# A change to a kernel

A Trainium2 kernel in raw Bass. Each change is traced through the code before it is run; then its result is given, and at the end why.

## The inputs

From the reference program:

~~~python
D_MODEL = 1024
BATCH = 1
SEQ = 256
DEPTH = 2
DEC_BATCH = 8
DEC_SEQ = 8
PAST_LEN = 1024
PAGE_SIZE = 128
N_A = DEPTH // 2
N_B = DEPTH - N_A
GLA_HEADS = 4
GLA_DK = D_MODEL // 2
GLA_DV = D_MODEL
GLA_DKH = GLA_DK // GLA_HEADS
GLA_DVH = GLA_DV // GLA_HEADS
GLA_GATE_RANK = 16
GLA_GATE_TAU = 16.0
GLA_CHUNK = 64
GLA_IN = 2 * GLA_DK + 2 * GLA_DV + GLA_GATE_RANK
FOX_HEADS = 8
FOX_HD = D_MODEL // FOX_HEADS
FOX_DIM = FOX_HEADS * FOX_HD
FOX_BLOCK_Q = 128
FOX_BF_MIN = 2.0
FOX_BF_MAX = 12.0
KV_OUT = 2 * FOX_DIM + FOX_HEADS
N_EXPERTS = 64
TOP_K = 8
N_GROUPS = 8
TOPK_GROUPS = 4
D_EXPERT = 256
D_SHARED = 256
ROUTED_SCALE = 2.5
EXPERT_BLOCK = 128
DEEPNORM_ALPHA = (2 * DEPTH) ** 0.25
DEEPNORM_BETA = (8 * DEPTH) ** -0.25
LN_EPS = 1e-5
RMS_EPS = 1e-6
kernel_name = 'yoco_gla_fox_moe_decoder_step'
~~~

The reference program's inputs, by name, type and shape:

~~~text
x_prompt: float32 [1, 256, 1024]
x_sample: float32 [8, 8, 1024]
c_prompt: float32 [1, 1024]
c_sample: float32 [8, 1024]
state_gla: float32 [1, 8, 4, 128, 256]
cache_k: float32 [80, 128, 8, 128]
cache_v: float32 [80, 128, 8, 128]
cache_logf: float32 [80, 128, 8]
page_table: int32 [8, 8]
gla_w_in: float32 [1, 1024, 3088]
gla_w_a2: float32 [1, 16, 512]
gla_b_a: float32 [1, 512]
gla_norm_g: float32 [1, 256]
gla_w_o: float32 [1, 1024, 1024]
kv_w_mod: float32 [1024, 2048]
kv_b_mod: float32 [2048]
kv_w: float32 [1024, 2056]
fox_b_f: float32 [8]
fox_w_q: float32 [1, 1024, 1024]
fox_w_o: float32 [1, 1024, 1024]
ada_w: float32 [2, 1024, 6144]
ada_b: float32 [2, 6144]
ln_g: float32 [2, 2, 1024]
ln_b: float32 [2, 2, 1024]
router_w: float32 [2, 1024, 64]
router_bias: float32 [2, 64]
exp_w_gate: float32 [2, 64, 1024, 256]
exp_w_up: float32 [2, 64, 1024, 256]
exp_w_down: float32 [2, 64, 256, 1024]
sh_w_gate: float32 [2, 1024, 256]
sh_w_up: float32 [2, 1024, 256]
sh_w_down: float32 [2, 256, 1024]
~~~

## The kernel

This version passes the check below. Parts that the changes do not touch are left out, as marked.

~~~python
from contextlib import ExitStack
import concourse.bass as bass
import numpy as np
from concourse import mybir
F32 = mybir.dt.float32
I32 = mybir.dt.int32
ALU = mybir.AluOpType
ACT = mybir.ActivationFunctionType
AX = mybir.AxisListType.X
ds = bass.ds
P = 128
D = 1024
# ... lines 13 to 19 stand in the diff
ST = 2
GH, GK, GV, RANK, CHUNK = 4, 128, 256, 16, 64
# ... lines 22 to 24 left out
PAGES, PAGE = 8, 128
PAST = PAGES * PAGE
CTX = PAST + DT
NE, TOPK, NG, TOPG, FE = 64, 8, 8, 4, 256
CAP = 64
BLOCKS = TOK // CAP
# ... lines 31 to 36 left out
ROUTED = 2.5
NOBODY = 1 << 13
# ... lines 39 to 53 left out
    def __init__(self, sem, name, banks, jobs, fixed={}):
        self.banks, self.at, self.so_far = banks, {}, {}
        counts, turns = [0] * len(banks), 0
        for job in jobs:
# ... lines 58 to 65 left out
    def bank(self, job):
        return self.banks[self.at[job][1]]
    def wait_free(self, eng, job):
        n, k = self.at[job]
        if n:
            eng.wait_ge(self.free[k], n)
    def wait_full(self, eng, job):
        n, k = self.at[job]
        eng.wait_ge(self.full[k], n + 1)
    def is_full(self, job):
        return self.full[self.at[job][1]]
    def is_free(self, job):
        return self.free[self.at[job][1]]
    def wait_freed(self, eng, job):
        n, k = self.at[job]
        eng.wait_ge(self.free[k], n + 1)
# ... lines 82 to 87 left out
        self.eng, self.sem, self.base, self.n = eng, sem, 0, 0
    def do(self, ins):
        ins.then_inc(self.sem, 1)
        self.n += 1
    def settle(self):
        self.eng.wait_ge(self.sem, self.base + self.n)
    def run(self, ins):
        self.do(ins)
        self.settle()
class WeightRing:
    def __init__(self):
        self.pos, self.loads, self.owner, self.items = 0, [0] * UNITS, [None] * UNITS, {}
    def take(self, key, units, freed_by, loads=1):
        if self.pos + units > UNITS:
            self.pos = 0
        u = self.pos
        self.pos = (u + units) % UNITS
        waits = {}
        for k in range(u, u + units):
            for s, n in self.owner[k] or ():
                waits[s.name] = (s, max(n, waits.get(s.name, (s, 0))[1]))
            self.owner[k] = freed_by if isinstance(freed_by, list) else [freed_by]
        self.loads[u] += loads
        self.items[key] = (u, self.loads[u], list(waits.values()))
    def at(self, unit):
        self.pos = unit
SMALL_LOADS = 6
Y_STORED = [[(l + 1) * len(range(s, NE, 3)) for s in range(3)] for l in range(2)]
# ... lines 116 to 149 left out
def hybrid_trunk_step(nc, W, O):
    ctx = ExitStack()
    sems = {}
    def sem(name):
        if name not in sems:
            sems[name] = ctx.enter_context(nc.semaphore(name))
        return sems[name]
    def sb(name, shape, dt=F32):
        return ctx.enter_context(nc.sbuf_tensor(name, shape, dt))
    def scratch(name, shape, dt=F32):
        return nc.dram_tensor(name, shape, dt)
    def dram(ap, offset, dims):
# ... lines 162 to 169 stand in the diff
        x = sb("x", [P, 3, D])
        u = sb("u", [P, 3, D])
        uT = sb("uT", [P, KT, TOK])
        mscale = sb("mscale", [P, 2, D])
        mshift = sb("mshift", [P, 2, D])
        mgate = sb("mgate", [P, 2, D])
        ln = sb("ln", [P, 2, D])
        work = sb("work", [P, 12200])
# ... lines 178 to 184 stand in the diff
        after8 = sb("after8", [64, 64])
        group64 = sb("group64", [P, 2])
        group8 = sb("group8", [64, 8])
# ... lines 188 to 195 stand in the diff
        ada_bias = sb("ada_bias", [P, 4, P])
# ... lines 197 to 202 left out
        b_f = sb("b_f", [P, FH])
# ... lines 204 to 210 stand in the diff
        stat = sb("stat", [P, 64])
        moment = sb("moment", [P, 3, 4])
        psum = [ctx.enter_context(nc.psum_tensor(f"bank{i}", [P, 512], F32)) for i in range(8)]
        cursor = [0]
        def carve(n, *shape):
            v = work[:, cursor[0]:cursor[0] + n]
            cursor[0] += n
            assert cursor[0] <= 12200, cursor[0]
            if len(shape) == 2:
                return v.rearrange("p (a b) -> p a b", a=shape[0], b=shape[1])
            if len(shape) == 3:
                return v.rearrange("p (a b c) -> p a b c", a=shape[0], b=shape[1], c=shape[2])
            return v
# ... lines 224 to 228 left out
        qz_all = carve(GH * 576)
# ... lines 230 to 249 left out
        v = u
# ... lines 251 to 257 stand in the diff
        hs = carve(3 * P, 3, P)
        hT = carve(3 * P, 3, P)
# ... lines 260 to 266 stand in the diff
        wgt = carve(3 * NE, 3, NE)
        wanted = carve(TOK)[0:NE, :]
# ... lines 269 to 271 left out
        flat_s, flat_h = (m[:, :, :].rearrange("p a b -> p (a b)") for m in (mscale, mshift))
# ... lines 273 to 280 stand in the diff
        sh_up = mgate[:, :, :].rearrange("p a (j n) -> p (a j) n", n=FE)
# ... lines 282 to 292 stand in the diff
        qT = carve(FH * TOK, FH, TOK)
# ... lines 294 to 319 left out
        def tile_rows(t):
            return TILES[t][1]
# ... lines 322 to 325 left out
        def state_of(t):
# ... lines 327 to 336 stand in the diff
            fox_act += ["exp_ready"] * (g >= 1) + ["p_exp_ready"] + ["pt_act"] * (2 * (g >= 1))
# ... lines 338 to 365 left out
        def wait(eng, event, n):
            eng.wait_ge(sem(owner_of[event]), counts[event][n - 1])
        def signal(event):
            s_name = owner_of[event]
            assert events[s_name][signalled[s_name]] == event, (event, signalled[s_name])
            signalled[s_name] += 1
            return sem(s_name)
        plan_jobs = [("suf", n) for n in range(2)]
# ... lines 374 to 383 stand in the diff
        stages = ["gla", "gla_o", "moe0", "kv", "fox", "moe1"]
# ... lines 385 to 394 left out
        def last_use(ring_of_banks, job):
            n, k = ring_of_banks.at[job]
            return (ring_of_banks.full[k], n + 1)
        wr = WeightRing()
        h_full, y_full = sem("h_full"), sem("y_full")
        kt_full, fo_full = sem("kt_full"), sem("fo_full")
        def plan():
# ... lines 402 to 419 left out
            def moe(l):
                wr.at(0)
                for e in range(NE):
# ... lines 423 to 432 stand in the diff
                wr.take(("w_q", j), 2, last_use(lin, ("w_q", 4 * j + 3)))
# ... lines 434 to 601 left out
        def _(pool):
            run = Steps(pool, sem("pool_step"))
            def triangle(out, compare, base, pattern, cm, fill=0.0):
                run.run(pool.affine_select(out=out, in_=out, pattern=pattern, compare_op=compare, fill=fill,
                                           base=base, channel_multiplier=cm))
# ... lines 607 to 622 left out
            pool.nop().then_inc(sem("rows_placed"), 1)
            pool.wait_ge(sem("page_col_loaded"), 16)
            pool.indirect_dma_start(
# ... lines 626 to 632 stand in the diff
# ... lines 633 to 635 left out
            run.do(pool.memset(qz_all[:, :], 0.0))
# ... lines 637 to 643 stand in the diff
                triangle(blocks, ALU.is_ge, 0, [[-w, size], [0, w]], 1)
# ... lines 645 to 653 left out
            triangle(causal[:, :], ALU.is_ge, 0, [[-1, P]], 1, NEG)
# ... lines 655 to 672 stand in the diff
# ... lines 673 to 677 left out
            pool.memset(qz_all[:, :], 0.0).then_inc(sem("qz_cleared"), 1)
# ... lines 679 to 683 left out
            def gather(s, landed):
                pool.sem_inc(sem("pool_passed"), 1)
                pool.indirect_dma_start(
# ... lines 687 to 735 stand in the diff
                        out=xg[:, 1, :], out_offset=None, in_=u_d,
                        in_offset=bass.IndirectOffsetOnAxis(ap=xi[:, 1:2], axis=0),
                        bounds_check=2 * TOK - 1, oob_is_err=False).then_inc(sem(f"over_xg{l}"), 16)
# ... lines 739 to 741 left out
            def overflow(l):
                def body(j):
# ... lines 744 to 758 stand in the diff
# ... lines 759 to 764 left out
            pool.nop().then_inc(sem("fox_cleared"), 1)
# ... lines 766 to 802 left out
        def _(act):
# ... lines 804 to 911 left out
            for t in range(3):
# ... lines 913 to 928 left out
                if t < ST:
                    diag = qz64.rearrange("p h (g s) -> p h g s", s=192)[:, :, :, 0:64]
                    src = bank3.rearrange("p h (g j) -> p h g j", g=2)
                else:
                    act.wait_ge(sem("qz_cleared"), 1)
# ... lines 934 to 939 stand in the diff
# ... lines 940 to 974 left out
            def moe_front(l):
                stage = f"moe{l}"
# ... lines 977 to 983 stand in the diff
# ... lines 984 to 988 left out
                wait(act, "router_full", l + 1)
# ... lines 990 to 997 stand in the diff
                if step == 0:
                    wait(act, "sh_gu_full", n)
                    for cols, gate, _ in shared_pieces(t):
                        ins = act.activation(h_sh[0:r, cols], gate, ACT.Silu)
                    ins.then_inc(signal("sh_silu"), 1)
                elif step == 1:
                    wait(act, "sh_turned", n)
                    act.copy(hT_sh[:, :, 0:r], psum[7][:, 0:2 * P].rearrange("p (f n) -> p f n", f=2)[:, :, 0:r])\
                       .then_inc(signal("sh_hT_ready"), 1)
                else:
                    wait(act, "sh_down_full", n)
                    act.copy(ysh[0:r, t, 0:512], psum[6][0:r, :])
                    act.copy(ysh[0:r, t, 512:1024], psum[7][0:r, :] if t < ST else psum[6][64:P, :])\
                       .then_inc(signal("sh_out"), 1)
            def experts(l):
                base = l * NE
                def y_out(e, s, n_stored):
# ... lines 1015 to 1021 stand in the diff
                    act.wait_ge(h_full, e + (base + 1))
                    act.activation(sil[:, s, :], psum[s][:, 0:P], ACT.Silu).then_inc(sem("sil_ready"), 1)
# ... lines 1024 to 1030 left out
                with act.Fori(1, SHARED_FROM) as i:
# ... lines 1032 to 1038 stand in the diff
                    for s in range(3):
# ... lines 1040 to 1052 left out
            def load_over_weights(l, j):
                col = act.value_load(ov_idx[0:1, ds(j, 1)], min_val=0, max_val=1023)
                with act.If(col < 512):
                    e = act.value_load(ov_e[0:1, ds(j, 1)], min_val=0, max_val=NE - 1)
                    act.dma_start(ring[:, 3:6, :].rearrange("p a n -> p (a n)"),
                                  W["exp_w"][l, ds(e, 1)].rearrange("o p n -> p (o n)")).then_inc(sem(f"over_w{l}"), 16)
                with act.Else():
                    act.nop()
            def overflow(l):
                done = sem(f"act_over{l}")
                def body(j):
# ... lines 1064 to 1087 stand in the diff
            std_tile(1, 1)
# ... lines 1089 to 1188 left out
            load_norm(1, 0)
# ... lines 1190 to 1196 stand in the diff
                act.dma_start(O["y_prompt"][0, t * P:(t + 1) * P, :], x[:, t, :]).then_inc(sem("y_out"), 16)
# ... lines 1198 to 1204 left out
        def _(dve):
            run = Steps(dve, sem("dve_step"))
            stt, tt, ts = dve.scalar_tensor_tensor, dve.tensor_tensor, dve.tensor_scalar
            def side(m, t):
                return m[0:tile_rows(t), 0 if t < ST else 1, :]
# ... lines 1210 to 1264 left out
            def normed_tile(n, t, last=False):
                r = tile_rows(t)
                scaled_tile(n, t, x[0:r, t, :], (ln[0:r, 0, :], ln[0:r, 1, :]), True if last else None)\
                    .then_inc(sem("ln_done"), 1)
# ... lines 1269 to 1385 left out
            def by_tile(a):
                return a.rearrange("p (t e) -> p t e", t=3)
            def choose(l):
# ... lines 1389 to 1416 left out
                tt(sel[:, :, :], by_tile(beaten), by_tile(allowed), ALU.not_equal).then_inc(signal("chosen"), 1)
            def list_rows(steps, out, to, rounds=range(CAP // 8)):
# ... lines 1419 to 1422 left out
                if CAP // 8 - 1 not in rounds:
# ... lines 1424 to 1441 stand in the diff
                index_rows(run, slice(0, NE), psum[turn.bank(job)][:, 0:NE])
# ... lines 1443 to 1452 stand in the diff
                run.run(tt(ov_row, ov_row, ov_code[:, :], ALU.mult))
                for n in range(OVER_LIST // 8):
                    run.run(dve.max(out=ov_top[0:1, 8 * n:8 * n + 8], in_=ov_row))
                    run.run(dve.match_replace(out=ov_row, in_to_replace=ov_top[0:1, 8 * n:8 * n + 8],
                                              in_values=ov_row, imm_value=0.0))
# ... lines 1458 to 1490 stand in the diff
                    dve.wait_ge(sem("xT_full"), e + (base + 1))
                    dve.tensor_copy(xT[:, s, :], psum[3 + s][:, :]).then_inc(sem("xT_ready"), 1)
                def rows_wanted(e, s):
# ... lines 1494 to 1500 stand in the diff
                    for cols, _, up in shared_pieces(t):
                        ins = tt(h_sh[0:r, cols], h_sh[0:r, cols], up, ALU.mult)
                    ins.then_inc(signal("sh_hidden"), 1)
                def list_rest(b, n):
                    last = list_rows(run, ov_listed, ov_tab[:, b, :, :], range(n, n + 2))
                    if last is not None:
                        run.run(last)
                def keep(t):
                    r = tile_rows(t)
                    run.run(stt(u[0:r, t, :], side(mgate, t), 1.0, ysh[0:r, t, :], ALU.add, ALU.mult))
# ... lines 1511 to 1519 stand in the diff
                        rows_turned(e + 1, (s + 1) % 3)
                    if not first:
                        rows_returned(e - 1, (s + 2) % 3)
# ... lines 1523 to 1533 left out
                for e in range(15, 60):
                    if e % 3 == 0 and shared_step(e // 3)[0] == 0:
# ... lines 1536 to 1547 stand in the diff
                        dve.nop().then_inc(signal("over_listed"), 1)
                    elif e in (50, 51) and l == 0:
                        fold_norm(1, 2, e - 50)
                    elif e > 56:
                        if e == 57:
                            dve.wait_ge(sem("gate_loaded"), 16 * 4 * (2 * l + 2))
                            wait(dve, "sh_out", 3 * l + 3)
                        keep(e - 57)
                for e in range(60, 64):
                    one(e, e % 3, fetch=(e < 61), turn_next=(e < 63))
                    if e == NE - 2:
                        wait(dve, "over_turned", l + 1)
                        index_rows(run, slice(NE, BLOCKS * NE), psum[6][:, 0:(BLOCKS - 1) * NE])
                        dve.nop().then_inc(signal("over_placed"), 1)
                rows_returned(NE - 1, 0)
# ... lines 1563 to 1569 stand in the diff
                    dve.wait_ge(sem(f"over_pe{l}"), j * 4 + 3)
                    dve.tensor_copy(hT[:, 1, :], psum[1][:, 2 * P:3 * P]).then_inc(done, 1)
                over_blocks(dve, body)
# ... lines 1573 to 1602 stand in the diff
                        normed_tile(2 * l + 1, t, last=True)
                    else:
                        modulated_tile(2 * l + 1, t)
                if mod is not None:
                    for t in range(3):
                        normed_tile(2 * l + 1, t)
                    dve.wait_ge(sem("ln_done"), 3 * (2 * l + 1) + 3)
# ... lines 1610 to 1752 left out
        def _(pe):
# ... lines 1754 to 1950 left out
            def moe_front(l):
# ... lines 1952 to 1965 left out
                route(2).then_inc(signal("router_full"), 1)
                wait(pe, "chosen", l + 1)
                for t, (t0, r) in enumerate(TILES):
                    ins = pe.transpose(psum[6][0:NE, t0:t0 + r], sel[0:r, t, :], ident[0:r, 0:r])
# ... lines 1970 to 1982 stand in the diff
                pe.transpose(psum[turn.bank(job)][:, 0:NE], tab2.rearrange("e h r -> e (h r)"), ident[0:NE, 0:NE])\
                    .then_inc(turn.is_full(job), 1)
            def shared_part(l, step, t):
# ... lines 1986 to 1992 stand in the diff
# ... lines 1993 to 1997 left out
                    ins.then_inc(signal("sh_gu_full"), 1)
# ... lines 1999 to 2039 left out
                        pe.wait_ge(sem("y_ready"), e + (base - 2))
                    turn_rows(s, sem("xT_full"))
                def one(e, s, i, fresh=False, last=False):
                    pe.wait_ge(sem("xT_ready"), e + (base + 1))
                    pe.wait_ge(unit_full[3 * s], (i + loads[0][s]) * 16)
                    gu = ring[:, 3 * s:3 * s + 2, :].rearrange("p a (k n) -> p k a n", n=FE)
                    gate_up(s, gu, h_full)
                    if not last:
                        s1 = (s + 1) % 3
                        rows(e + 1, s1, i + (s + 1) // 3, fresh=fresh)
                    pe.wait_ge(sem("h_ready"), e + (base + 1))
                    turn_hidden(s, sem("hT_full"))
                    pe.wait_ge(unit_full[3 * s + 2], (i + loads[1][s]) * 16)
                    pe.wait_ge(sem("hT_ready"), e + (base + 1))
                    down(s, ring[:, 3 * s + 2, :].rearrange("p (f n) -> p f n", f=2), y_full)
# ... lines 2055 to 2074 left out
            def overflow(l):
                done = sem(f"over_pe{l}")
                def body(j):
                    pe.wait_ge(sem(f"over_xg{l}"), j * 16 + 16)
                    pe.wait_ge(sem("y_ready"), NE * (l + 1) - 2)
# ... lines 2080 to 2084 left out
                    turn_hidden(1, done)
# ... lines 2086 to 2113 stand in the diff
                for c in range(KT):
# ... lines 2115 to 2293 left out
                product(("fox_wo", j, 2), 2, units[j])
# ... lines 2295 to 2301 stand in the diff
    nc = bacc.Bacc("TRN2", target_bir_lowering=False, num_devices=1)
# ... lines 2303 to 2311 left out
~~~

## The check

Each version is built for the chip and then run in the instruction-level simulator with its race detector on. The run must end, and the outputs must be finite and agree with the reference within bounds. A version can fail by a data race, a semaphore race, a deadlock, NaN or inf, wrong values, a read of memory that it has not written, or a refusal by the build. The simulator fills memory that was never written with NaN and refuses most reads of bytes that still belong to an earlier tile.

## Change 1, to the kernel above

~~~diff
--- before.py
+++ after.py
@@ -13,7 +13,7 @@
 KT = D // P
 SEQ, DB, DT = 256, 8, 8
 TOK = SEQ + DB * DT
-COMB_DVE = 384
+ROW = 512 + 64
 SHARED_FROM = 7
 SHARED_TO = SHARED_FROM + 9
 TILES = [(0, 128), (128, 128), (256, 64)]
@@ -162,8 +162,8 @@
         return bass.AP(tensor=ap.tensor, offset=offset, ap=dims)
     with ctx:
         mod_d = scratch("mod_d", [ADA_N // 2 * 32, D])[:, :]
-        u_d = scratch("u_d", [TOK * 2, 512])[:, :]
-        pair_d = scratch("pair_d", [TOK * TOPK * 2, 512])[:, :]
+        u_d = scratch("u_d", [TOK * 2, ROW])[:, :]
+        sum_d = [scratch(f"sum_d{l}", [TOK * 2, 512])[:, :] for l in range(2)]
         bias_d = scratch("bias_d", [FH * DB, CTX])[:, :]
         fq_d = scratch("fq_d", [DB * DT, FH])[:, :]
         ring = sb("ring", [P, UNITS, UNIT])
@@ -178,7 +178,6 @@
         ident = sb("ident", [P, P])
         ones = sb("ones", [P, P])
         upto = sb("upto", [P, P])
-        before = sb("before", [P, P])
         upto64 = sb("upto64", [P, P])
         after64 = sb("after64", [P, P])
         upto8 = sb("upto8", [64, 64])
@@ -188,8 +187,7 @@
         causal = sb("causal", [P, P])
         causal8 = sb("causal8", [P, DT])
         tri8 = sb("tri8", [P, 8, 8])
-        pair0 = sb("pair0", [NE, TOK])
-        nth = sb("nth", [P, TOPK])
+        code = sb("code", [NE, TOK])
         half_id = sb("half_id", [P, 1])
         ov_code = sb("ov_code", [1, (BLOCKS - 1) * NE])
         cT = sb("cT", [P, KT, 32])
@@ -204,7 +202,7 @@
         pages = sb("pages", [1, DB * PAGES], I32)
         page_col = sb("page_col", [DB * PAGES, 1], I32)
         alrT = sb("alrT", [RANK, TOK])
-        w8 = sb("w8", [P, 3, TOPK])
+        slot_w = sb("slot_w", [P, 3])
         ov_idx = sb("ov_idx", [1, OVER_LIST], I32)
         ov_e = sb("ov_e", [1, OVER_LIST], I32)
         eps = sb("eps", [P, 2])
@@ -251,7 +249,7 @@
         cursor[0] = 0
         ysh = carve(3 * D, 3, D)
         moe_end = cursor[0]
-        xg = carve(3 * 512, 3, 512)
+        xg = carve(3 * ROW, 3, ROW)
         xT = carve(3 * 512, 3, 512)
         y_sb = carve(3 * 512, 3, 512)
         sil = carve(3 * P, 3, P)
@@ -260,7 +258,6 @@
         h_sh = carve(FE)
         hT_sh = carve(FE, 2, P)
         xidx = carve(BLOCKS * NE).bitcast(I32)
-        yidx = carve(BLOCKS * NE).bitcast(I32)
         xi = carve(4).bitcast(I32)
         yi = carve(4).bitcast(I32)
         sel = carve(3 * NE, 3, NE)
@@ -273,8 +270,6 @@
         score, biased, top8, beaten, tied, allowed = (flat_s[:, n * 3 * NE:(n + 1) * 3 * NE] for n in range(6))
         small = flat_s[:, 6 * 3 * NE:6 * 3 * NE + 128]
         listed = flat_s[0:NE, 1280:1280 + CAP]
-        selT = flat_s[0:NE, 1408:1408 + TOK]
-        eq3 = flat_h[:, 0:3 * TOPK * NE].rearrange("p (t k e) -> p t k e", t=3, k=TOPK)
         ov_row = flat_h[0:1, 1536:1536 + 4 * NE]
         tab2 = flat_h[0:NE, 1792:1792 + P].rearrange("p (h r) -> p h r", h=2)
         sh_gate = u[:, 0:2, :].rearrange("p a (j n) -> p (a j) n", n=FE)
@@ -282,11 +277,7 @@
         sh_down = ln
         ov_down = ring[:, 5, :].rearrange("p (f n) -> p f n", f=2)
         cursor[0] = moe_end
-        y_pairs = [carve(4 * D, 4, D) for _ in range(2)]
-        y_pairs += [ring[:, 2 * n:2 * n + 2, :].rearrange("p a (j n) -> p (a j) n", n=D) for n in range(4)]
-        diag = uT[:, :, :].rearrange("p c n -> p (c n)")
-        diag = [diag[0:r, t * TOPK * P:t * TOPK * P + TOPK * r].rearrange("p (k n) -> p k n", k=TOPK)
-                for t, (_, r) in enumerate(TILES)]
+        y_sum = carve(3 * D, 3, D)
         cursor[0] = 0
         kTp = carve(FH * SEQ, FH, SEQ)
         kTs = carve(FH * 64, FH, 64)
@@ -327,10 +318,10 @@
             return (upto64, after64, group64, 2) if t < ST else (upto8, after8, group8, 8)
         def sample_ada(b):
             return int(1 <= b <= ADA_IN_SAMPLE - 2)
-        moe_pe = ["router_full", "selT_full", "order_full"] + ["sh_gu_full", "sh_turned", "sh_down_full"] * 3 + ["over_turned"]
-        moe_act = ["sigmoid_ready", "selT_ready"] + ["sh_silu", "sh_hT_ready", "sh_out"] * 3
-        moe_dve = ["chosen", "tab2_ready", "index_ready", "over_ready", "weighed"]
-        moe_dve += ["sh_hidden"] * 3 + ["diag_ready", "over_listed", "over_placed"]
+        moe_pe = ["router_full", "selT_full", "counts_full"] + ["sh_gu_full", "sh_turned", "sh_down_full"] * 3 + ["over_turned"]
+        moe_act = ["sigmoid_ready"] + ["sh_silu", "sh_hT_ready", "sh_out"] * 3
+        moe_dve = ["chosen", "weights_ready", "tab2_ready", "index_ready", "over_ready", "counted"]
+        moe_dve += ["sh_hidden"] * 3 + ["over_listed", "over_placed"]
         fox_pe, fox_act, fox_dve = ["table_full"] * 4, [], ["table_ready", "kn_ready"]
         for g in range(GROUPS):
             fox_pe += ["ps_full"] + ["ogT_full"] * (g >= 2) + ["pt_full"] * (3 * (g >= 1)) + ["p_turned", "po_full"]
@@ -374,10 +365,8 @@
         plan_jobs += [("w_in", j, t) for j in range(GLA_FIRST) for t in range(3)]
         plan_jobs += [("w_in", j, t) for t in range(3) for j in range(GLA_FIRST, W_IN_N // 512)]
         plan_jobs += [("gla_wo", j, t) for t in range(3) for j in range(2)]
-        plan_jobs += [("comb", 0, t) for t in range(3)]
         plan_jobs += [("kv", j, t) for (j, t), _ in KV_SLOTS] + [("w_q", h) for h in range(FH)]
         plan_jobs += [("fox_wo", j, t) for t in range(3) for j in range(2)]
-        plan_jobs += [("comb", 1, t) for t in range(3)]
         lin = BankRing(sem, "lin", [0, 1, 5], plan_jobs,
                        {**{("w_in", j, t): 2 for j in range(GLA_FIRST, W_IN_N // 512) for t in range(3)},
                         **{("fox_wo", j, t): (2 * t + j) % 3 for j in range(2) for t in range(3)}})
@@ -423,10 +412,9 @@
                     wr.take(("gate_up", l, e), 2, (h_full, NE * l + e + 1))
                     wr.take(("down", l, e), 1, (y_full, NE * l + e + 1))
             moe(0)
+            wr.at(3)
+            wr.take(("over",), 3, (sem("sums_stored"), 1), loads=0)
             wr.at(0)
-            for n in range(2, 6):
-                by_pe = (sem("pairs_half"), n // 2 + 1) if n % 2 == 0 else last_use(lin, ("comb", 0, n // 2))
-                wr.take(("pairs", n), 2, [(sem("pairs_used"), n + 1), by_pe], loads=0)
             for j in range(4):
                 wr.take(("kv", j), 2, last_use(lin, ("kv", j, 2)))
             for j in range(2):
@@ -626,7 +614,7 @@
                 out=mgate[0:DB * PAGES, 0, :], out_offset=None,
                 in_=W["cache_logf"].rearrange("n r h -> n (r h)"),
                 in_offset=bass.IndirectOffsetOnAxis(ap=page_col[:, 0:1], axis=0)).then_inc(sem("lf_loaded"), 16)
-            for m in (upto, before, upto64, after64, upto8, after8, ones, group64, group8):
+            for m in (upto, upto64, after64, upto8, after8, ones, group64, group8):
                 run.do(pool.memset(m[:, :], 1.0))
             run.do(pool.memset(causal[:, :], 0.0))
             run.do(pool.memset(eps[:, 0:1], LN_EPS))
@@ -637,7 +625,6 @@
             run.settle()
             pool.wait_ge(sem("lf_loaded"), 16)
             triangle(upto[:, :], ALU.is_ge, 0, [[1, P]], -1)
-            triangle(before[:, :], ALU.is_ge, -1, [[1, P]], -1)
             for m, w in ((after64, 64), (upto64, 64), (after8, 8), (upto8, 8)):
                 size = m.shape[1] // w
                 blocks = m[:, :].rearrange("p (b c) -> p b c", c=w)
@@ -655,18 +642,21 @@
             for i in range(4):
                 triangle(causal8[32 * i:32 * i + 32, :], ALU.is_ge, 0, [[-1, DT]], 1, NEG)
             triangle(tri8[:, :, :], ALU.is_ge, -1, [[1, 8], [-1, 8]], 0)
-            run.do(pool.iota(pair0[:, :].bitcast(I32), pattern=[[-TOPK, TOK]], base=NOBODY, channel_multiplier=0))
-            run.do(pool.iota(nth[:, :].bitcast(I32), pattern=[[1, TOPK]], base=1, channel_multiplier=0))
+            run.do(pool.iota(code[:, :].bitcast(I32), pattern=[[-1, TOK]], base=NOBODY, channel_multiplier=0))
             run.run(pool.memset(half_id[:, :], 0.0))
             triangle(half_id[:, :], ALU.is_ge, 63, [[0, 1]], -1, 1.0)
             run.do(pool.iota(ov_code[:, :].bitcast(I32), pattern=[[-1, (BLOCKS - 1) * NE]], base=1000 - NE,
                              channel_multiplier=0))
             run.settle()
-            run.do(pool.tensor_copy(pair0[:, :], pair0[:, :].bitcast(I32)))
-            run.do(pool.tensor_copy(nth[:, :], nth[:, :].bitcast(I32)))
+            run.do(pool.tensor_copy(code[:, :], code[:, :].bitcast(I32)))
             run.do(pool.tensor_copy(ov_code[:, :], ov_code[:, :].bitcast(I32)))
             run.settle()
             pool.nop().then_inc(sem_const, 1)
+            for l in range(2):
+                whole = sum_d[l].rearrange("(p a) n -> p (a n)", a=5)
+                for half in range(2):
+                    pool.dma_start(whole[:, half * 1280:(half + 1) * 1280], qz_all[:, 0:1280])\
+                        .then_inc(sem("sums_cleared"), 16)
             def store_ada(n):
                 wait(pool, "ada_added", n + 1)
                 pool.dma_start(dram(mod_d, n // 2 * 32 * D + n % 2 * 512, [[P, 4], [D, 32], [1, P]]),
@@ -687,49 +677,56 @@
                     out=xg[:, s, :], out_offset=None, in_=u_d,
                     in_offset=bass.IndirectOffsetOnAxis(ap=xi[:, s:s + 1], axis=0),
                     bounds_check=2 * TOK - 1, oob_is_err=False).then_inc(landed, 16)
-            def scatter(s, stored):
+            def scatter(l, s, stored):
                 pool.sem_inc(sem("pool_passed"), 1)
                 pool.indirect_dma_start(
-                    out=pair_d, out_offset=bass.IndirectOffsetOnAxis(ap=yi[:, s:s + 1], axis=0),
+                    out=sum_d[l], out_offset=bass.IndirectOffsetOnAxis(ap=yi[:, s:s + 1], axis=0),
                     in_=y_sb[:, s, :], in_offset=None,
-                    bounds_check=2 * TOK * TOPK - 1, oob_is_err=False).then_inc(stored, 16)
+                    bounds_check=2 * TOK - 1, oob_is_err=False, compute_op=ALU.add).then_inc(stored, 16)
             def experts(l):
                 base = l * NE
                 wait(pool, "index_ready", l + 1)
                 for t in range(3):
                     pool.wait_ge(sem(f"u_stored{t}"), 16 * (l + 1))
-                def one(e, s, first=False, last=False):
+                pool.wait_ge(sem("weights_stored"), 16 * 6 * (l + 1))
+                pool.wait_ge(sem("sums_cleared"), 16 * 4)
+                stored_l = [Y_STORED[l - 1][s] if l else 0 for s in range(3)]
+                def one(e, s, i, first=False, last=False):
                     if not last:
                         pool.wait_ge(sem("xT_full"), e + (base + 1))
                         pool.wait_ge(sem("xi_ready"), e + (base + 4))
                         gather(s, sem(f"xg_full{s}"))
                     if not first:
                         pool.wait_ge(sem("yi_ready"), e + base)
-                        scatter((s + 2) % 3, sem(f"y_stored{(s + 2) % 3}"))
+                        if not (isinstance(e, int) and e == 1):
+                            prior = (s + 1) % 3
+                            pool.wait_ge(sem(f"y_stored{prior}"), (i + (stored_l[prior] + s // 2)) * 16)
+                        scatter(l, (s + 2) % 3, sem(f"y_stored{(s + 2) % 3}"))
                 pool.wait_ge(sem("xi_ready"), base + 3)
                 for e in range(3):
                     gather(e, sem(f"xg_full{e}"))
                 for e in range(3):
-                    one(e, e, first=(e == 0))
+                    one(e, e, 0, first=(e == 0))
                 with pool.Fori(1, 20) as i:
                     for s in range(3):
-                        one(i * 3 + s, s)
+                        one(i * 3 + s, s, i)
                 for e in range(60, 64):
-                    one(e, e % 3, last=(e >= 61))
+                    one(e, e % 3, e // 3, last=(e >= 61))
                     if e == 62:
                         wait(pool, "over_placed", l + 1)
                         pool.wait_ge(sem("xT_full"), NE * l + NE - 2)
                         pool.wait_ge(sem("y_stored1"), 16 * Y_STORED[l][1])
                         gather_over(l, 0)
                 pool.wait_ge(sem("yi_ready"), base + NE)
-                scatter(0, sem("y_stored0"))
+                pool.wait_ge(sem("y_stored2"), 16 * Y_STORED[l][2])
+                scatter(l, 0, sem("y_stored0"))
             def gather_over(l, j):
                 done = sem(f"pool_over{l}")
                 col = pool.value_load(ov_idx[0:1, ds(j, 1)], min_val=0, max_val=1023)
                 with pool.If(col < 512):
                     col = pool.value_load(ov_idx[0:1, ds(j, 1)], min_val=0, max_val=BLOCKS * NE - 1)
                     pool.tensor_copy(xi[:, 1:2], xidx[:, ds(col, 1)]).then_inc(done, 1)
-                    pool.tensor_copy(yi[:, 1:2], yidx[:, ds(col, 1)]).then_inc(done, 1)
+                    pool.tensor_copy(yi[:, 1:2], xidx[:, ds(col, 1)]).then_inc(done, 1)
                     pool.wait_ge(done, j * 2 + 2)
                     pool.sem_inc(sem("pool_passed"), 1)
                     pool.indirect_dma_start(
@@ -744,15 +741,16 @@
                     pool.wait_ge(sem(f"act_over{l}"), j * 2 + 2)
                     pool.sem_inc(sem("pool_passed"), 1)
                     pool.indirect_dma_start(
-                        out=pair_d, out_offset=bass.IndirectOffsetOnAxis(ap=yi[:, 1:2], axis=0),
+                        out=sum_d[l], out_offset=bass.IndirectOffsetOnAxis(ap=yi[:, 1:2], axis=0),
                         in_=y_sb[:, 1, :], in_offset=None,
-                        bounds_check=2 * TOK * TOPK - 1, oob_is_err=False).then_inc(sem(f"over_stored{l}"), 16)
+                        bounds_check=2 * TOK - 1, oob_is_err=False, compute_op=ALU.add)\
+                        .then_inc(sem(f"over_stored{l}"), 16)
                     pool.wait_ge(sem(f"over_stored{l}"), j * 16 + 16)
                     gather_over(l, j + 1)
-                over_blocks(pool, body)
                 for s in (0, 2):
                     pool.wait_ge(sem(f"y_stored{s}"), 16 * Y_STORED[l][s])
-                pool.nop().then_inc(sem("pairs_stored"), 1)
+                over_blocks(pool, body)
+                pool.nop().then_inc(sem("sums_stored"), 1)
             dispatch(0)
             experts(0)
             overflow(0)
@@ -934,6 +932,8 @@
                     diag = qz8.rearrange("p h (g s) -> p h g s", s=72)[:, :, :, 0:8]
                     src = bank3[:, :, 0:64].rearrange("p h (g j) -> p h g j", g=8)
                 run.settle()
+                if t == 0:
+                    act.wait_ge(sem("sums_cleared"), 16 * 4)
                 act.copy(diag, src).then_inc(signal("qdT_ready"), 1)
                 if t == ST:
                     for n in range(ST):
@@ -977,7 +977,7 @@
                 def store_u(t):
                     t0, r = TILES[t]
                     u_ready(act, stage, t)
-                    act.dma_start(u_d[2 * t0:2 * (t0 + r), :].rearrange("(p a) n -> p a n", a=2),
+                    act.dma_start(u_d[2 * t0:2 * (t0 + r), 0:512].rearrange("(p a) n -> p a n", a=2),
                                   u[0:r, t, :].rearrange("p (a n) -> p a n", a=2)).then_inc(sem(f"u_stored{t}"), 16)
                     turned_tile(stage, t)
                 std_tile(2 * l, 0)
@@ -990,8 +990,11 @@
                 act.activation(score[:, 0:2 * NE], psum[2][:, 0:2 * NE], ACT.Sigmoid)
                 act.activation(score[0:64, 2 * NE:3 * NE], psum[2][0:64, 2 * NE:3 * NE], ACT.Sigmoid)\
                    .then_inc(signal("sigmoid_ready"), 1)
-                wait(act, "selT_full", l + 1)
-                act.copy(selT, psum[6][0:NE, 0:TOK]).then_inc(signal("selT_ready"), 1)
+                wait(act, "weights_ready", l + 1)
+                for t, (t0, r) in enumerate(TILES):
+                    for half in range(2):
+                        act.dma_start(dram(u_d, (2 * t0 + half) * ROW + 512, [[2 * ROW, r], [1, NE]]), wgt[0:r, t, :])\
+                           .then_inc(sem("weights_stored"), 16)
             def shared_part(l, step, t):
                 r = tile_rows(t)
                 n = 3 * l + t + 1
@@ -1015,7 +1018,8 @@
                     act.wait_ge(y_full, e + (base + 1))
                     if n_stored is not None:
                         act.wait_ge(sem(f"y_stored{s}"), n_stored)
-                    act.copy(y_sb[:, s, :], psum[3 + s][:, :]).then_inc(sem("y_ready"), 1)
+                    act.activation(y_sb[:, s, :], psum[3 + s][:, :], ACT.Copy, scale=slot_w[:, s:s + 1])\
+                       .then_inc(sem("y_ready"), 1)
                 def one(e, s, i, first=False):
                     if not first:
                         y_out(e - 1, (s + 2) % 3, stored_before(e - 1, (s + 2) % 3, i))
@@ -1032,7 +1036,7 @@
                     for s in range(3):
                         one(i * 3 + s, s, i)
                 if l == 0:
-                    wait(act, "weighed", 1)
+                    wait(act, "counted", 1)
                     load_modulation(2, 1, "kv")
                 for i in range(SHARED_FROM, SHARED_TO):
                     shared_part(l, *shared_step(i))
@@ -1064,24 +1068,21 @@
                     act.wait_ge(sem(f"over_pe{l}"), j * 4 + 2)
                     act.activation(sil[:, 1, :], psum[1][:, 0:P], ACT.Silu).then_inc(done, 1)
                     act.wait_ge(sem(f"over_pe{l}"), j * 4 + 4)
-                    act.copy(y_sb[:, 1, :], psum[4][:, :]).then_inc(done, 1)
+                    act.activation(y_sb[:, 1, :], psum[4][:, :], ACT.Copy, scale=slot_w[:, 1:2]).then_inc(done, 1)
                     load_over_weights(l, j + 1)
                     act.wait_ge(sem(f"over_stored{l}"), j * 16 + 16)
                     act.sem_inc(sem("act_passed"), 1)
                 act.wait_ge(sem("y_stored1"), 16 * Y_STORED[l][1])
                 over_blocks(act, body)
-            def load_pairs(l):
-                act.wait_ge(sem("pairs_stored"), l + 1)
-                for n in range(6):
-                    t, half = divmod(n, 2)
-                    t0, r = TILES[t]
-                    act.dma_start(y_pairs[n][0:r, :, :],
-                                  dram(pair_d, (t0 * TOPK + 4 * half) * D, [[TOPK * D, r], [1, 4 * D]]))\
-                       .then_inc(sem(f"pairs_loaded{n}"), 16)
+            def load_sums(l):
+                act.wait_ge(sem("sums_stored"), l + 1)
+                for t, (t0, r) in enumerate(TILES):
+                    act.dma_start(y_sum[0:r, t, :], sum_d[l][2 * t0:2 * (t0 + r), :].rearrange("(p a) n -> p (a n)", a=2))\
+                       .then_inc(sem(f"sums_loaded{t}"), 16)
             moe_front(0)
             experts(0)
             overflow(0)
-            load_pairs(0)
+            load_sums(0)
             act.dma_start(w_small[:, :, 0:FH], W["kv_w_rest"][0].rearrange("p (c n) -> p c n", c=KT))\
                .then_inc(sem("router_loaded"), 16)
             std_tile(1, 0)
@@ -1190,7 +1191,7 @@
             moe_front(1)
             experts(1)
             overflow(1)
-            load_pairs(1)
+            load_sums(1)
             std(3)
             for t in range(2):
                 act.wait_ge(sem("ln_done"), 9 + t + 1)
@@ -1424,18 +1425,14 @@
                     return None
                 return ts(to, out.unsqueeze(1).to_broadcast([NE, 2, CAP]), -1.0, float(NOBODY), ALU.mult, ALU.add)
             def index_rows(steps, cols, bank):
-                steps.run(dve.tensor_copy(yidx[:, cols], bank))
-                steps.run(ts(xidx[:, cols], yidx[:, cols], 3, None, ALU.arith_shift_right))
-                steps.do(ts(xidx[:, cols], xidx[:, cols], 2.0, half_id[:, 0:1], ALU.mult, ALU.add))
-                steps.do(ts(yidx[:, cols], yidx[:, cols], 2.0, half_id[:, 0:1], ALU.mult, ALU.add))
-                steps.settle()
+                steps.run(dve.tensor_copy(xidx[:, cols], bank))
+                steps.run(ts(xidx[:, cols], xidx[:, cols], 2.0, half_id[:, 0:1], ALU.mult, ALU.add))
             def moe_front(l):
                 dve.wait_ge(sem("router_loaded"), 16 * (2 + 3 * l))
                 choose(l)
-                normed_tile(2 * l, 0)
-                wait(dve, "order_full", l + 1)
-                run.run(tt(wanted, pair0[:, :], psum[7][0:NE, NE:NE + TOK], ALU.subtract))
-                run.run(tt(wanted, wanted, selT, ALU.mult))
+                weigh(l)
+                wait(dve, "selT_full", l + 1)
+                run.run(tt(wanted, code[:, :], psum[6][0:NE, 0:TOK], ALU.mult))
                 list_rows(run, listed, tab2).then_inc(signal("tab2_ready"), 1)
                 job = ("places", l)
                 turn.wait_full(dve, job)
@@ -1443,10 +1440,11 @@
                 dve.nop().then_inc(turn.is_free(job), 1)
                 dve.nop().then_inc(signal("index_ready"), 1)
             def norm_rest(l):
-                for t in (1, 2):
+                for t in range(3):
                     normed_tile(2 * l, t)
                 dve.wait_ge(sem("ln_done"), 6 * l + 3)
-            def find_overflow():
+            def find_overflow(l):
+                wait(dve, "counts_full", l + 1)
                 for b in range(1, BLOCKS):
                     run.do(ts(ov_row[:, (b - 1) * NE:b * NE], psum[7][0:1, 0:NE], float(CAP * b), None, ALU.is_gt))
                 run.settle()
@@ -1458,33 +1456,14 @@
                 run.run(ts(ov_idx[0:1, :], ov_top[0:1, :], -1.0, 1000.0, ALU.mult, ALU.add))
                 ts(ov_e[0:1, :], ov_idx[0:1, :], NE - 1, None, ALU.bitwise_and).then_inc(signal("over_ready"), 1)
             def weigh(l):
+                wait(dve, "chosen", l + 1)
                 rsum, rinv = small[:, 72:75], small[:, 76:79]
                 w3 = wgt[:, :, :]
                 run.run(tt(w3, by_tile(score), sel[:, :, :], ALU.mult))
                 run.run(dve.tensor_reduce(rsum, w3, AX, ALU.add))
                 run.run(dve.reciprocal(rinv, rsum))
-                run.run(stt(w3, w3, ROUTED, rinv.unsqueeze(2).to_broadcast([P, 3, NE]), ALU.mult, ALU.mult))
-                run.do(stt(by_tile(beaten)[:, 0:2, :], by_tile(psum[6][:, TOK:512])[:, 0:2, :], 1.0, sel[:, 0:2, :],
-                           ALU.add, ALU.mult))
-                run.do(stt(by_tile(beaten)[0:64, 2, :], by_tile(psum[6][:, TOK:512])[0:64, 2, :], 1.0, sel[0:64, 2, :],
-                           ALU.add, ALU.mult))
-                run.settle()
-                wide = [P, TOPK, NE]
-                for t in range(3):
-                    run.do(tt(eq3[:, t, :, :], by_tile(beaten)[:, t, :].unsqueeze(1).to_broadcast(wide),
-                              nth[:, :].unsqueeze(2).to_broadcast(wide), ALU.is_equal))
-                run.settle()
-                for t in range(3):
-                    run.do(tt(eq3[:, t, :, :], eq3[:, t, :, :], wgt[:, t, :].unsqueeze(1).to_broadcast(wide), ALU.mult))
-                run.settle()
-                run.run(dve.tensor_reduce(w8[:, :, :], eq3, AX, ALU.add))
-            def spread_weights():
-                for t in range(3):
-                    r = tile_rows(t)
-                    run.do(tt(diag[t], ident[0:r, 0:r].unsqueeze(1).to_broadcast([r, TOPK, r]),
-                              w8[0:r, t, :].unsqueeze(2).to_broadcast([r, TOPK, r]), ALU.mult))
-                run.settle()
-                dve.nop().then_inc(signal("diag_ready"), 1)
+                stt(w3, w3, ROUTED, rinv.unsqueeze(2).to_broadcast([P, 3, NE]), ALU.mult, ALU.mult)\
+                    .then_inc(signal("weights_ready"), 1)
             def experts(l):
                 base = l * NE
                 def rows_turned(e, s):
@@ -1494,7 +1473,7 @@
                     dve.tensor_copy(xi[:, s:s + 1], xidx[:, ds(e, 1)]).then_inc(sem("xi_ready"), 1)
                 def rows_returned(e, s):
                     dve.wait_ge(sem("y_ready"), e + (base + 1))
-                    dve.tensor_copy(yi[:, s:s + 1], yidx[:, ds(e, 1)]).then_inc(sem("yi_ready"), 1)
+                    dve.tensor_copy(yi[:, s:s + 1], xidx[:, ds(e, 1)]).then_inc(sem("yi_ready"), 1)
                 def shared_hidden(l, t):
                     r = tile_rows(t)
                     wait(dve, "sh_silu", 3 * l + t + 1)
@@ -1511,9 +1490,10 @@
                     run.run(stt(x[0:r, t, :], x[0:r, t, :], ALPHA, u[0:r, t, :], ALU.mult, ALU.add))
                 def one(e, s, first=False, fetch=True, turn_next=True):
                     dve.wait_ge(sem("sil_ready"), e + (base + 1))
+                    tt(hs[:, s, :], sil[:, s, :], psum[s][:, P:2 * P], ALU.mult).then_inc(sem("h_ready"), 1)
+                    dve.tensor_copy(slot_w[:, s:s + 1], xg[:, s, ds(e + 512, 1)])
                     if fetch:
                         rows_wanted(e + 3, s)
-                    tt(hs[:, s, :], sil[:, s, :], psum[s][:, P:2 * P], ALU.mult).then_inc(sem("h_ready"), 1)
                     dve.wait_ge(sem("hT_full"), e + (base + 1))
                     dve.tensor_copy(hT[:, s, :], psum[s][:, 2 * P:3 * P]).then_inc(sem("hT_ready"), 1)
                     if turn_next:
@@ -1536,12 +1516,9 @@
                         shared_hidden(l, shared_step(e // 3)[1])
                     one(e, e % 3)
                     if e == 15:
-                        find_overflow()
+                        find_overflow(l)
                     elif e == 17:
-                        weigh(l)
-                        dve.nop().then_inc(signal("weighed"), 1)
-                    elif e == 43:
-                        spread_weights()
+                        dve.nop().then_inc(signal("counted"), 1)
                     elif 24 <= e < 43 and (e - 24) % 5 < 4:
                         list_rest((e - 24) // 5, 2 * ((e - 24) % 5))
                     elif e == 44:
@@ -1563,7 +1540,9 @@
             def overflow(l):
                 done = sem(f"over_dve{l}")
                 def body(j):
+                    e = dve.value_load(ov_e[0:1, ds(j, 1)], min_val=0, max_val=NE - 1)
                     dve.wait_ge(sem(f"over_pe{l}"), j * 4 + 1)
+                    dve.tensor_copy(slot_w[:, 1:2], xg[:, 1, ds(e + 512, 1)]).then_inc(sem("over_weight"), 1)
                     dve.tensor_copy(xT[:, 1, :], psum[4][:, :]).then_inc(done, 1)
                     dve.wait_ge(sem(f"act_over{l}"), j * 2 + 1)
                     tt(hs[:, 1, :], sil[:, 1, :], psum[1][:, P:2 * P], ALU.mult).then_inc(done, 1)
@@ -1573,30 +1552,8 @@
             def combine(l, mod=None):
                 for t in range(3):
                     r = tile_rows(t)
-                    acc = u[0:r, t, 0:COMB_DVE]
-                    for half in range(2):
-                        n = 2 * t + half
-                        dve.wait_ge(sem(f"pairs_loaded{n}"), 16 * (l + 1))
-                        for j in range(4):
-                            pair, w = y_pairs[n][0:r, j, 0:COMB_DVE], w8[0:r, t, 4 * half + j:4 * half + j + 1]
-                            if half + j == 0:
-                                ins = ts(acc, pair, w, None, ALU.mult)
-                            else:
-                                ins = stt(acc, pair, w, acc, ALU.mult, ALU.add)
-                            if j < 3:
-                                run.run(ins)
-                        ins.then_inc(sem("pairs_used"), 1)
-                        dve.wait_ge(sem("pairs_used"), 6 * l + n + 1)
-                    gate = side(mgate, t)
-                    run.do(stt(acc, gate[:, 0:COMB_DVE], 1.0, acc, ALU.add, ALU.mult))
-                    job = ("comb", l, t)
-                    lin.wait_full(dve, job)
-                    run.do(stt(u[0:r, t, COMB_DVE:512], gate[:, COMB_DVE:512], 1.0, psum[(2, 6, 7)[t]][0:r, 0:512 - COMB_DVE],
-                               ALU.add, ALU.mult))
-                    stt(u[0:r, t, 512:1024], gate[:, 512:1024], 1.0, psum[lin.bank(job)][0:r, :], ALU.add, ALU.mult)\
-                        .then_inc(lin.is_free(job), 1)
-                    run.settle()
-                    lin.wait_freed(dve, job)
+                    dve.wait_ge(sem(f"sums_loaded{t}"), 16 * (l + 1))
+                    run.run(stt(u[0:r, t, :], side(mgate, t), 1.0, y_sum[0:r, t, :], ALU.add, ALU.mult))
                     run.run(tt(x[0:r, t, :], x[0:r, t, :], u[0:r, t, :], ALU.add))
                     moments_tile(2 * l + 1, t)
                     if mod is None:
@@ -1970,13 +1927,8 @@
                 ins.then_inc(signal("selT_full"), 1)
                 for t in range(3):
                     r = tile_rows(t)
-                    mm(psum[7][:, 0:NE], ones[0:r, :], sel[0:r, t, :], start=(t == 0), stop=(t == 2))
-                wait(pe, "selT_ready", l + 1)
-                mm(psum[7][0:NE, NE:NE + TOK], before[0:NE, 0:NE], selT, start=True, stop=True)\
-                    .then_inc(signal("order_full"), 1)
-                for t, (t0, r) in enumerate(TILES):
-                    mm(psum[6][0:r, TOK + t * NE:TOK + (t + 1) * NE], selT[:, t0:t0 + r], before[0:NE, 0:NE],
-                       start=True, stop=True)
+                    ins = mm(psum[7][:, 0:NE], ones[0:r, :], sel[0:r, t, :], start=(t == 0), stop=(t == 2))
+                ins.then_inc(signal("counts_full"), 1)
                 wait(pe, "tab2_ready", l + 1)
                 job = ("places", l)
                 turn.wait_free(pe, job)
@@ -1986,7 +1938,7 @@
                 t0, r = TILES[t]
                 n = 3 * l + t
                 if step == 0:
-                    wait(pe, "weighed", l + 1)
+                    wait(pe, "counted", l + 1)
                     pe.wait_ge(sem("shared_loaded"), 48 * (l + 1))
                     if n:
                         wait(pe, "sh_out", n)
@@ -2086,28 +2038,9 @@
                     pe.wait_ge(sem(f"over_dve{l}"), j * 3 + 3)
                     down(1, ov_down, done)
                 over_blocks(pe, body)
-            def combine(l):
-                wait(pe, "diag_ready", l + 1)
-                wait(pe, "over_placed", l + 1)
-                pe.wait_ge(sem("y_ready"), NE * (l + 1))
-                for t in range(3):
-                    r = tile_rows(t)
-                    job = ("comb", l, t)
-                    lin.wait_free(pe, job)
-                    for half in range(2):
-                        n = 2 * t + half
-                        pe.wait_ge(sem(f"pairs_loaded{n}"), 16 * (l + 1))
-                        for j in range(4):
-                            ends = dict(start=(half + j == 0), stop=(half == 1 and j == 3))
-                            mm(psum[(2, 6, 7)[t]][0:r, 0:512 - COMB_DVE], diag[t][:, 4 * half + j, :],
-                               y_pairs[n][0:r, j, COMB_DVE:512], **ends)
-                            ins = mm(psum[lin.bank(job)][0:r, :], diag[t][:, 4 * half + j, :],
-                                     y_pairs[n][0:r, j, 512:1024], **ends)
-                        ins.then_inc(lin.is_full(job) if half else sem("pairs_half"), 1)
             moe_front(0)
             experts(0)
             overflow(0)
-            combine(0)
             def forget_gates(t):
                 t0, r = TILES[t]
                 turn.wait_drained(pe, ("kv", t, 1))
@@ -2295,7 +2228,6 @@
             moe_front(1)
             experts(1)
             overflow(1)
-            combine(1)
 def kernel(**inputs):
     import concourse.bacc as bacc
     from concourse.bass_utils import run_bass_kernel_spmd
~~~

### Trace

1. Hunks in order.
- `COMB_DVE` goes; `ROW = 576`. `u_d` becomes [640, 576]; `sum_d[0..1]` of [640, 512] replace `pair_d`.
- `before`, `pair0`, `nth`, `w8`, `yidx`, `selT`, `eq3`, `y_pairs`, `diag` go; `code`, `slot_w`, `y_sum` come; `xg` rows are 576 wide.
- Event lists lose `selT_ready`, `order_full`, `diag_ready`, `weighed`; gain `weights_ready`, `counts_full`, `counted`.
- `comb` jobs leave `lin`; the ring plan puts `("over",)` on units 3 to 5.
- Pool: the sums are cleared from `qz_all`; scatters accumulate and wait for one another; `y_stored0/2` waits move before `over_blocks`.
- ACT: waits `sums_cleared`, stores `wgt` into `u_d` columns 512:576, scales y by `slot_w`, `load_sums`.
- DVE: `weigh` early, `index_rows` shorter, `slot_w` copies, simpler `combine`.
- PE: order matmuls and `combine` go.

2. Sum clearing. 640*512 = 327680 = 128*2560, so `"(p a) n -> p (a n)", a=5` gives [128, 2560], cut into two of 1280. `qz_all` has 4*576 = 2304 columns, memset and settled. Four DMAs give 64; Pool waits `16 * 4` before any scatter, ACT before its first `diag` copy. The later `pool.memset(qz_all)` has its waits left out. It prepares the t == ST layout after t = 0 and 1, and ACT has passed 64 at t = 0. The forecast assumes its omitted waits include that use.

3. Event order. DVE signals chosen, weights_ready (`weigh`), tab2_ready, index_ready, over_ready (e = 15), counted (e = 17), matching `moe_dve`. PE signals router_full, selT_full, counts_full. ACT signals sigmoid_ready and then the shared ones. `weigh` waits `chosen`, which precedes it on DVE; ACT's `weights_ready` comes after its sigmoid. No cycle.

4. Indices. `code` = 8192 - t; times `sel`, top values, then `-v + 8192` gives t, or 8192 for an empty slot. `xidx` = 2t + half, at most 639 for a real row; an empty one is at least 16384 and exceeds `2 * TOK - 1`. Rows of one scatter are unique, so the duplicate-index loss which the Trainium skill's page DMA: Bandwidth & Descriptors describes does not arise within one DMA.

5. Across scatters, that page says a competing write between an accumulate's read and write is lost, and that only the full semaphore orders them. Do the waits cover every predecessor? Scatter e-1 in `one(e, s, i)` waits slot `(s+1)%3` at `i + s//2`.
- e=1: no predecessor, skipped by the int test.
- e=2, i=0: slot 0 at 1, scatter 0.
- e=3, i=1, s=0: slot 1 at 1, scatter 1. e=4: slot 2 at 1, scatter 2. e=5: slot 0 at 2, scatter 3.
- e=59, i=19, s=2: slot 0 at 20, scatter 57.
- e=60: slot 1 at 20, scatter 58; e=61: slot 2 at 20, scatter 59; e=62: slot 0 at 21, scatter 60; e=63, i=21: slot 1 at 21, scatter 61.
- The last scatter, 63, waits `Y_STORED[l][2]` = 21, scatter 62.
For l=1 the offsets are 22, 21, 21. By induction exactly one accumulate is in flight. Overflow scatters follow waits on slots 1, 0 and 2, and each waits `over_stored`.

6. Weights. The stores hit offset `(2*t0+half)*576 + 512`, step 1152, 64 values; with `u_d[..., 0:512]` they are disjoint. Six DMAs, Pool waits 96(l+1). `slot_w` reads column 512+e of the gathered row, so each (token, half) row carries its expert's weight. Spare partitions 64:128 of t=2 are computed but not stored.

7. Could gather e+3 overwrite `xg[:, s]` before the `slot_w` copy? Gather waits `xi_ready` at e+base+4, raised by `rows_wanted(e+3, s)`, issued after the copy on strict-FIFO DVE. `gather_over(l, 0)` waits `over_placed`, signalled after `one(62)`, past the e=61 copy.

8. Could ACT read `slot_w` too early? The copy has no increment, but `hT_ready` is on a later DVE instruction, PE waits for it before `down`, ACT waits `y_full`. Reverse direction: `sil_ready` of e comes after `y_out(e-1)`, so slot s was consumed. In overflow, `over_pe` 1 follows `y_ready` at NE(l+1)-2, covering expert 61. `over_weight` has no waiter, which blocks nobody. DVE's `value_load` of `ov_e` follows the e=15 write through the xT_ready, h_full, sil_ready rounds of later experts.

9. The ACT Copy with a [P, 1] scale is an ordinary operand per the Trainium skill's page ScalarE: Activation LUTs. `compute_op` is issued from GpSimd, where accumulation is allowed.

10. PSUM. DVE reads selT from bank 6 and counts from bank 7; PE writes these again only in `shared_part`, after `counted`, behind settled reads. The removed PE `combine` held waits on `y_ready`, `over_placed`, `diag_ready`. Does KV work overwrite banks 0, 1, 5 early? Its uT comes from u, from DVE `combine`, from `sums_loaded`, from `sums_stored`, after all scatters and hence all y reads. Ordered.

11. Ring. kv 0 on units 0,1 waits h_full 64; kv 1 on 2,3 waits y_full 64 and `sums_stored`; kv 2 on 4,5 waits `sums_stored`; kv 3 on 6,7 waits expert 62. Overflow weights live in 3 to 5 and are read before `over_stored`. Closed.

12. `y_sum` takes work columns 3072:6144, over `xg` (3072:4800) and part of `xT` (4800:6336). Loads follow `sums_stored`, after scatter 63 and the overflow scatters, which together follow all reads of both. `y_sb` begins at 6336, outside.

13. Are `y_sum` tiles 1 and 2 (4096:6144) overwritten by KV-stage buffers while `combine` handles them? The old tiles 1 and 2 lay in the ring, so this alias is new. `kTp` and `kTs` end at 2560 and `qT` begins there; what follows `qT`, its writers and the Pool clear before `fox_cleared` are left out. DVE's own writers are ordered; another engine's would need a wait that is not printed. It stays open.

14. Empty slots keep old `xg` bytes. The new 64 columns need finite data there too; `dispatch` is left out. Work space shrinks: +192 for `xg`, -320 for `yidx`. The moved `wgt` write lies between `sel` and `wanted`, both already written in the same front phase.

15. `normed_tile` for tile 0 moves to `norm_rest`, which still produces three counts before `ln_done` 6l+3. DVE nops in `find_overflow`'s wake follow settled work.

16. Nothing printed fails. The riskiest new access is the accumulating scatter, closed by `pool.wait_ge(sem(f"y_stored{prior}"), ...)`. The residual risk is the `y_sum` alias of step 13, a possible race only, then the fill of `xg`. A pass is forecast.

Verdict before the run: it passes the check (chance of passing: 69 in 100).

### Result

The version passed the check. It also gave the right result on a Trainium2 chip.

## Why change 1 passed

A near version failed with a data race:

~~~text
RaceCondition: Single-core race (core 0)
READ(work) without proper synchronization with prior op WRITE(work) which is DVE instruction #219, but this READ is only synchronized with DVE instructions through #218.
Prior Instruction I-4410 : DVE TensorTensor wait:S[dve_step]>=141 out=[dt.float32@work_set+9864:[[12200, 128], [1, 192]]] in=[dt.float32@mscale_set+576:[[2048, 128], [1, 192]], dt.float32@mscale_set+960:[[2048, 128], [1, 192]]] op=AluOpType.not_equal  update:S[dve_event]++1
[cut]
~~~

From that version to this one:

~~~diff
--- before.py
+++ after.py
@@ -1431,5 +1431,5 @@
                 dve.wait_ge(sem("router_loaded"), 16 * (2 + 3 * l))
                 choose(l)
-                weigh()
+                weigh(l)
                 wait(dve, "selT_full", l + 1)
                 run.run(tt(wanted, code[:, :], psum[6][0:NE, 0:TOK], ALU.mult))
@@ -1456,5 +1456,6 @@
                 run.run(ts(ov_idx[0:1, :], ov_top[0:1, :], -1.0, 1000.0, ALU.mult, ALU.add))
                 ts(ov_e[0:1, :], ov_idx[0:1, :], NE - 1, None, ALU.bitwise_and).then_inc(signal("over_ready"), 1)
-            def weigh():
+            def weigh(l):
+                wait(dve, "chosen", l + 1)
                 rsum, rinv = small[:, 72:75], small[:, 76:79]
                 w3 = wgt[:, :, :]
@@ -1491,5 +1492,5 @@
                     dve.wait_ge(sem("sil_ready"), e + (base + 1))
                     tt(hs[:, s, :], sil[:, s, :], psum[s][:, P:2 * P], ALU.mult).then_inc(sem("h_ready"), 1)
-                    run.do(dve.tensor_copy(slot_w[:, s:s + 1], xg[:, s, ds(e + 512, 1)]))
+                    dve.tensor_copy(slot_w[:, s:s + 1], xg[:, s, ds(e + 512, 1)])
                     if fetch:
                         rows_wanted(e + 3, s)
~~~

The easiest place to break was the moved `weigh(l)`. `choose(l)` ends with the `ALU.not_equal` op that writes `sel` and increments only `signal("chosen")`, which `run.settle()` on `dve_step` never counts. The first op of `weigh`, `tt(w3, by_tile(score), sel[:, :, :], ALU.mult)`, follows at once. `wait(dve, "chosen", l + 1)` holds it until `sel` has landed.

The near version lacked that wait. Its message names the writer: `not_equal`, output at work+9864 with 192 columns, `S[dve_event]++1`, DVE instruction #219, while the read is ordered only through #218. Adding the carves up to `sel` gives 9864. The reader is cut off; it is likely that first multiply.

The rule is in the message, and the VectorE page agrees: the DRAIN does not make a same-engine read-after-write safe. In the kernel before, `weigh` ran at `e == 17`, after DVE had waited `order_full`, which PE signals after waiting `chosen`; that chain protected the read.

The accumulating scatters are the other real risk. `pool.wait_ge(sem(f"y_stored{prior}"), (i + (stored_l[prior] + s // 2)) * 16)` makes each wait for the one before; no run of a version without it is shown.

The trace in hindsight. Step 5 carried the forecast, and its counts recompute correctly. Step 3 cites the deciding wait, "`weigh` waits `chosen`", but tests it only for a cycle, never for the visibility of `sel`.

Step 10 is false in "PE writes these again only in `shared_part`": the overflow table goes to bank 6 too, as `index_rows(run, slice(NE, BLOCKS * NE), psum[6][:, 0:(BLOCKS - 1) * NE])` after `over_turned` shows. This does no harm.

Steps 2, 13 and 14 rested on left-out lines; step 11 also assumed the ring size. The simulator pass settles, for the checker, the doubts on the `y_sum` alias, the later clear of `qz_all` and the fill of `xg`. The chip run shows right values only.

To carry over. When a block moves to directly behind its producer on VectorE, check that the reader is held by an explicit drain or by a wait that covers the producer, on the very semaphore that the producer increments or through a chain such as `order_full`'s; a step counter whose counts all come before that producer does not cover it.
